# A change to a kernel

A Trainium2 kernel in Tile. Each change is traced through the code before it is run; then its result is given, and at the end why.

## The inputs

From the reference program:

~~~python
D_MODEL = 1024
BATCH = 1
SEQ = 256
DEPTH = 2
GRID_W = 64
CTX_LEN = 256
N_MIXERS = 4
N_CONV = len(range(0, DEPTH, N_MIXERS))
N_DIFF = len(range(1, DEPTH, N_MIXERS))
N_CHUNK = len(range(2, DEPTH, N_MIXERS))
N_SWA = len(range(3, DEPTH, N_MIXERS))
N_DENSE = len(range(0, DEPTH, 2))
N_MOE = len(range(1, DEPTH, 2))
HEAD_DIM = 64
ROPE_HALF = HEAD_DIM // 2
ROPE_BASE = 10000.0
Q_BLOCK = 128
DIFF_HEADS = D_MODEL // (2 * HEAD_DIM)
SWA_Q_HEADS = D_MODEL // HEAD_DIM
SWA_KV_HEADS = 4
SWA_GROUP = SWA_Q_HEADS // SWA_KV_HEADS
SWA_WINDOW = 128
CHUNK = 128
CM_WIDTH = 2 * D_MODEL
CM_GROUPS = 8
FFN_DIM = 2816
N_EXPERTS = 8
TOP_K = 2
MOE_BLOCK = 256
EPS = 1e-6
kernel_name = "hybrid_interleaved_diffusion_backbone"
~~~

The reference program's inputs, by name, type and shape:

~~~text
x: float32 [1, 256, 1024]
c: float32 [1, 1024]
ctx: float32 [1, 256, 1024]
c_ctx: float32 [1024]
ada_w: float32 [2, 1024, 6144]
ada_b: float32 [2, 6144]
norm_mix_g: float32 [2, 1024]
norm_ffn_g: float32 [2, 1024]
sc_in_w: float32 [1, 1024, 3072]
sc_conv_w: float32 [1, 3, 1024]
sc_out_w: float32 [1, 1024, 1024]
da_qkv_w: float32 [1, 1024, 3072]
da_out_w: float32 [1, 1024, 1024]
da_q_norm_g: float32 [1, 64]
da_k_norm_g: float32 [1, 64]
da_lambda: float32 [1, 4, 64]
da_sub_norm_g: float32 [1, 128]
cm_in_w: float32 [0, 1024, 4096]
cm_in_b: float32 [0, 4096]
cm_v_norm_g: float32 [0, 2048]
cm_ws: float32 [0, 8, 128, 128]
cm_bs: float32 [0, 8, 128]
cm_out_w: float32 [0, 2048, 1024]
sw_qkv_w: float32 [0, 1024, 1536]
sw_out_w: float32 [0, 1024, 1024]
sw_q_norm_g: float32 [0, 64]
sw_k_norm_g: float32 [0, 64]
sw_sink: float32 [0, 16]
ffn_w1: float32 [1, 1024, 2816]
ffn_w3: float32 [1, 1024, 2816]
ffn_w2: float32 [1, 2816, 1024]
moe_router_w: float32 [1, 1024, 8]
moe_router_b: float32 [1, 8]
moe_w1: float32 [1, 8, 1024, 2816]
moe_w3: float32 [1, 8, 1024, 2816]
moe_w2: float32 [1, 8, 2816, 1024]
~~~

## The kernel

This version passes the check below. Parts that the changes do not touch are left out, as marked.

~~~python
import math
from collections import deque
from contextlib import ExitStack
import numpy as np
import concourse.bass as bass
import concourse.tile as tile
from concourse import mybir
from concourse.masks import make_identity
from concourse._compat import with_exitstack
F32 = mybir.dt.float32
F32R = mybir.dt.float32r
BF16 = mybir.dt.bfloat16
AF = mybir.ActivationFunctionType
OP = mybir.AluOpType
AX = mybir.AxisListType
PSUM = bass.MemoryType.PSUM
P = 128
D = 1024
KT = D // P
T = 256
T2 = 2 * T
F = 2816
FT = F // P
EPS = 1e-6
U = 2048
B = U // P
GROUPS = (6, 8, 8)
ADA_PE = (0, 1, 3)
NE = 8
HV = (0, 63)
NCH = FT // 2
LAM = 0.8 - 0.6 * math.exp(-0.3)
class Loads:
    def __init__(self, nc, aps, slots):
        self.nc, self.aps, self.free, self.got, self.n = nc, aps, deque(slots), {}, 0
        self.short, self.until, self.limit = [], 0, len(aps)
    def advance(self, most=99):
        while self.free and self.n < self.limit and most:
            t = self.free.popleft()
            self.nc.sync.dma_start(t, self.aps[self.n])
            self.got[self.n] = t
            self.n += 1
            most -= 1
    def take(self, n):
        return self.got[n]
    def done(self, n):
        t = self.got.pop(n)
        if all(t is not x for x in self.short) or self.n < self.until:
            self.free.append(t)
        self.advance()
class Parts:
    def __init__(self, nc, loads, engines, slots):
        self.nc, self.loads, self.engines, self.free = nc, loads, engines, deque(slots)
        self.got, self.n, self.cur, self.spent, self.left, self.holding = {}, 0, 0, [], [], False
        self.limit, self.last_use = len(loads.aps), None
    def pump(self, most=99, between=None):
        while self.free and self.n in self.loads.got and self.n < self.limit and most:
            raw = self.loads.take(self.n)
            hi, lo = self.free.popleft()
            for c0, es in self.engines(self.n):
                if self.n in HV:
                    self.nc.vector.tensor_copy(hi[:, c0], raw[:, c0])
                else:
                    self.nc.scalar.copy(hi[:, c0], raw[:, c0])
                if between is not None:
                    between()
                for engine, c in es:
                    engine.tensor_tensor(out=lo[:, c], in0=raw[:, c], in1=hi[:, c].bitcast(F32), op=OP.subtract)
            self.loads.done(self.n)
            self.got[self.n] = hi, lo
            self.n += 1
            most -= 1
    def unit(self):
        if not self.holding:
            self.release()
        if self.cur not in self.got:
            self.pump()
        self.spent.append(self.cur)
        self.cur += 1
        return self.got[self.cur - 1]
    def __next__(self):
        if not self.left:
            hi, lo = self.unit()
            self.left = [(hi[:, b * P:(b + 1) * P], lo[:, b * P:(b + 1) * P]) for b in reversed(range(B))]
        return self.left.pop()
    def __iter__(self):
        return self
    def release(self, most=99):
        self.holding = False
        keep = [self.spent.pop()] if self.left else []
        for n in self.spent:
            self.free.append(self.got.pop(n))
        self.spent = keep
        self.pump(most)
    def give(self, n):
        for u in self.spent[:n]:
            t = self.got.pop(u)
            if t[0] is not self.last_use:
                self.free.append(t)
        self.spent = self.spent[n:]
        self.holding = bool(self.spent)
        self.pump(1)
@with_exitstack
def backbone(ctx: ExitStack, tc: tile.TileContext, i, out, stage=9):
    nc = tc.nc
    V, A, PE, PO = nc.vector, nc.scalar, nc.tensor, nc.gpsimd
    ctx.enter_context(tc.manual_schedule())
    const = ctx.enter_context(tc.tile_pool(name="const", bufs=1, reuse_waits="tile"))
    sm = ctx.enter_context(tc.tile_pool(name="sm", bufs=2, reuse_waits="tile"))
    held, temp = ExitStack(), ExitStack()
    p0 = held.enter_context(tc.tile_pool(name="p0", bufs=1, reuse_waits="tile"))
    tp = temp.enter_context(tc.tile_pool(name="tp", bufs=1, reuse_waits="tile"))
    def raw_slots(pool, n, name):
        return [pool.tile([P, U], F32, name=f"{name}{k}") for k in range(n)]
    def part_slots(pool, n, name):
        return [(pool.tile([P, U], F32R, name=f"{name}h{k}"), pool.tile([P, U], F32R, name=f"{name}l{k}")) for k in range(n)]
    units = [i["w0"][u] for u in range(49)] + [i["w1"][u] for u in range(16)]
    for e in range(NE):
        for c in range(NCH):
            units += [i["moe"][e, 3 * c], i["moe"][e, 3 * c + 1]]
            if e or c:
                e0, c0 = (e, c - 1) if c else (e - 1, NCH - 1)
                units.append(i["moe"][e0, 3 * c0 + 2])
    units.append(i["moe"][NE - 1, 3 * NCH - 1])
    ada_slots = raw_slots(const, 2, "ra")
    raws = raw_slots(const, 3, "rw")
    loads = Loads(nc, units, raws)
    ALL = slice(None)
    def engines(u):
        if u >= 69:
            return [(c, [(V, c)]) for c in (slice(0, 1024), slice(1024, U))]
        return [(ALL, [(V, ALL)])]
    slots = part_slots(const, 3, "w")
    parts = Parts(nc, loads, engines, slots)
    aloads = Loads(nc, [i["ada"][l, u] for l in range(2) for u in range(24)], ada_slots)
    def mm3(ps, wh, wl, xh, xl, first, last):
        PE.matmul(ps, wh, xh, start=first, stop=False)
        PE.matmul(ps, wh, xl, start=False, stop=False)
        PE.matmul(ps, wl, xh, start=False, stop=last)
    def mm(ps, w, hi, lo, c=slice(None), between=None):
        w = iter(w)
        for k in range(len(hi)):
            mm3(ps, *next(w), hi[k][:, c], lo[k][:, c], k == 0, k == len(hi) - 1)
            if k == 7 and between is not None:
                between()
    def half(s):
        return slice(s * T, (s + 1) * T)
    early = ExitStack()
    ctxp = early.enter_context(tc.tile_pool(name="ctxp", bufs=1, side="right", reuse_waits="tile"))
    cb = ctxp.tile([P, 2, D], F32, name="cb")
    cbf = cb.rearrange("p s d -> p (s d)")
    cT = p0.tile([P, KT, 2], F32, name="cT")
    xall = [pool.tile([P, KT, T], F32, name=f"x{n}") for n, pool in (("l", const), ("c", ctxp))]
    X = [[x[:, k] for k in range(KT)] for x in xall]
    adab = p0.tile([P, 2, 48], F32, name="adab")
    gain = p0.tile([P, 4, KT], F32, name="gain")
    convw = p0.tile([P, 3, KT], F32, name="convw")
    ones = const.tile([P, P], F32, name="ones")
    V.memset(ones, 1.0 / D)
    eps = const.tile([P, 1], F32, name="eps")
    V.memset(eps, EPS)
    one = const.tile([1, P], F32, name="one")
    V.memset(one, 1.0)
    ident = const.tile([P, P], F32, name="ident")
    make_identity(nc, ident)
    qkg = p0.tile([P, P], F32, name="qkg")
    rope = p0.tile([P, 2, 2, 2, 64], F32, name="rope")
    subg = const.tile([P, 1], F32, name="subg")
    nlam = const.tile([P, 1], F32, name="nlam")
    def attention_constants(p):
        nc.gpsimd.dma_start(qkg, i["qkg"].to_broadcast([P, P]))
        nc.gpsimd.dma_start(subg, i["subg"])
        tab = p.tile([P, 2, 2, 64], F32, name="tab")
        nc.gpsimd.dma_start(tab, i["rope"])
        lp = p.tile([P, 4, 64], F32, name="lp")
# ... lines 176 to 187 left out
        ld = p.tile([P, 2], F32, name="ld")
        for a in range(2):
            junk = p.tile([P, 64], F32, name="ljunk")
            V.scalar_tensor_tensor(junk, lp[:, 2 * a], 1.0, lp[:, 2 * a + 1], op0=OP.mult, op1=OP.mult, accum_out=ld[:, a:a + 1])
        A.activation(ld, ld, AF.Exp)
        V.tensor_tensor(out=nlam, in0=ld[:, 1:2], in1=ld[:, 0:1], op=OP.subtract)
        V.tensor_scalar(nlam, nlam, -LAM, None, op0=OP.add)
        yield
    def ada_end(l, u, m, src, ns=2):
        V.tensor_tensor(out=m[:, :, :ns], in0=src[:, :, :ns],
                        in1=adab[:, l, 2 * u:2 * u + 2, None].to_broadcast([P, 2, ns]), op=OP.add)
        if u % 12 < 8:
            g = gain[:, 2 * l + u // 12, u % 12:u % 12 + 1]
            V.tensor_scalar(m[:, 1, :ns], m[:, 1, :ns], 1.0, g, op0=OP.add, op1=OP.mult)
    def ada(l, u, ns=2):
        raw = aloads.take(24 * l + u)
        m = const.tile([P, 2, 2], F32, name=f"mod{l}_{u}")
        for a in range(2):
            for s in range(ns):
                junk = tp.tile([P, D], BF16, name="junk")
                V.scalar_tensor_tensor(junk, raw[:, a * D:(a + 1) * D], 1.0, cb[:, s], op0=OP.mult, op1=OP.mult,
                                       accum_out=m[:, a, s:s + 1])
        aloads.done(24 * l + u)
        ada_end(l, u, m, m, ns)
        return m
    def ada_pe(u):
        raw = aloads.take(u)
        ps = sps.tile([P, 2, 2], F32, name="st")
# ... lines 216 to 222 left out
        m = const.tile([P, 2, 2], F32, name=f"mod0_{u}")
        ada_end(0, u, m, ps)
        yield m
    class Squares:
        def __init__(self, pool=tp, bufs=5):
            self.acc, self.sq, self.pool, self.bufs = None, None, pool, bufs
        def put(self, x):
            new = self.pool.tile([P, T], F32, name="sq", bufs=self.bufs)
            A.activation(new, x, AF.Square)
            self.sum()
            self.sq = new
        def sum(self):
            if self.sq is not None:
                if self.acc is not None:
                    V.tensor_tensor(out=self.sq, in0=self.acc, in1=self.sq, op=OP.add)
                self.acc, self.sq = self.sq, None
            return self.acc
    def mean(acc, ps):
        PE.matmul(ps, ones, acc.sum(), start=True, stop=True)
        return ps
    def rstd(ps, s):
        rs = tp.tile([P, T], F32, name=f"rs{s}")
        A.activation(rs, ps, AF.Sqrt, bias=eps, scale=1.0)
        V.reciprocal(rs, rs)
        return rs
    def modulate(jobs):
        todo = deque()
        def low(s, t, m, hi, lo):
            V.scalar_tensor_tensor(lo[:, half(s)], t, m[:, 0, s:s + 1], hi[:, half(s)].bitcast(F32), op0=OP.add, op1=OP.subtract)
        for k, s, rs, m, hi, lo in jobs:
            t = tp.tile([P, T], F32, name="mt", bufs=5)
            V.scalar_tensor_tensor(t, X[s][k], m[:, 1, s:s + 1], rs, op0=OP.mult, op1=OP.mult)
            A.activation(hi[:, half(s)], t, AF.Identity, bias=m[:, 0, s:s + 1], scale=1.0)
            todo.append((s, t, m, hi, lo))
            if len(todo) > 2:
                low(*todo.popleft())
        for j in todo:
            low(*j)
    def gated(ps, k, g, s):
        V.scalar_tensor_tensor(X[s][k], ps, g[:, k % 2, s:s + 1], X[s][k], op0=OP.mult, op1=OP.add)
    nc.sync.dma_start(cT, i["cT"])
    start = ExitStack()
    pn = start.enter_context(tc.tile_pool(name="start", bufs=1, side="right", reuse_waits="tile"))
# ... lines 266 to 270 left out
    psc = pss.enter_context(tc.tile_pool(name="psc", bufs=1, space=PSUM, reuse_waits="tile"))
    sps = pss.enter_context(tc.tile_pool(name="pss", bufs=1, space=PSUM, reuse_waits="tile"))
    ps = [psc.tile([P, T2], F32, name=f"cb{n}") for n in range(4)]
    for n in range(4):
        PE.matmul(ps[n], one, crow[:, n * T2:(n + 1) * T2], start=True, stop=True)
    loads.limit = 1
# ... lines 277 to 281 left out
    loads.limit = 2
    loads.advance()
    aloads.advance(2)
    loads.limit = 3
# ... lines 286 to 291 left out
    def sums(s):
        c = sps.tile([P, 2], F32, name=f"st{s + 1}")
        acc = accs[s].sum()
        for t in range(2):
            PE.matmul(c[:, t:t + 1], acc[:, t * P:(t + 1) * P], ones[:, :1], start=True, stop=True)
        return c
    def root(c):
        r = sm.tile([P, 2], F32, name="col")
        A.activation(r, c, AF.Sqrt, bias=eps, scale=1.0)
        return r
    def spread_sums(s, r):
        V.reciprocal(r, r)
        pr = sps.tile([P, T], F32, name=f"st{s + 1}")
        for t in range(2):
            PE.matmul(pr[:, t * P:(t + 1) * P], r[:, t:t + 1].to_broadcast([P, P]), ident, start=True, stop=True)
        rs[s] = tp.tile([P, T], F32, name=f"rs{s}")
        A.copy(rs[s], pr)
# ... lines 309 to 321 left out
    def between():
        ms.append(next(run0))
        for s in range(2):
            spread_sums(s, r[s])
# ... lines 326 to 333 left out
    psp = l0.enter_context(tc.tile_pool(name="ps0", bufs=7, space=PSUM, reuse_waits="tile"))
    sps = l0.enter_context(tc.tile_pool(name="ps0s", bufs=1, space=PSUM, reuse_waits="tile"))
    def bank():
        return psp.tile([P, T2], F32, name="mm")
    def st():
        return sps.tile([P, T], F32, name="st")
    ah = [p0.tile([P, T2], F32R, name=f"ah{k}") for k in range(KT)]
    al = [p0.tile([P, T2], F32R, name=f"al{k}") for k in range(KT)]
    w = parts
    first = [bank() for _ in range(6)]
    def mod(k):
        modulate([(k, s, rs[s], ms[k], ah[k], al[k]) for s in range(2)])
    def main(k, between=None):
        for n, f in enumerate(first):
            mm3(f, *next(w), ah[k], al[k], k == 0, k == KT - 1)
            if n == 2 and between is not None:
                between()
# ... lines 351 to 354 left out
    parts.limit = 1
# ... lines 356 to 360 left out
    parts.limit = 2
# ... lines 362 to 370 left out
    parts.limit = 3
    parts.pump()
    loads.limit = len(units)
# ... lines 374 to 380 left out
    parts.limit = len(units)
# ... lines 382 to 386 left out
    with tc.tile_pool(name="sc", bufs=1, reuse_waits="tile") as pc:
        yp = [pc.tile([P, 2, T + 2], F32, name=f"yp{n}") for n in range(2)]
        for y in yp:
            V.memset(y, 0.0)
        uh = [pc.tile([P, T2], F32R, name=f"uh{k}") for k in range(KT)]
        ul = [pc.tile([P, T2], F32R, name=f"ul{k}") for k in range(KT)]
        def conv(j, cg, xv, bg):
            y = yp[j % 2]
            c = tp.tile([P, T2], F32, name="cs")
# ... lines 396 to 398 left out
            t = tp.tile([P, 2, T], F32, name="ct")
# ... lines 400 to 415 left out
        ps = [bank() for _ in range(4)]
# ... lines 417 to 424 left out
        def last_tiles(n, hi, lo, gates, acc, mods):
# ... lines 426 to 430 left out
            def norm(s):
                rs = rstd(mean(acc[s], st()), s)
                return [(k, s, rs, mods[k], ah[k], al[k]) for k in range(KT)]
            def add(f, m, s):
                gated(f[:, :T], m, gates[m // 2], s)
                acc[s].put(X[s][m])
# ... lines 437 to 460 left out
    with tc.tile_pool(name="ac", bufs=1, reuse_waits="tile") as pc, tc.tile_pool(name="ffn", bufs=9, reuse_waits="tile") as hp:
        consts = attention_constants(pc)
        def between():
            modulate(then())
            parts.pump(1)
        def h_tile():
            return hp.tile([P, T2], F32R, name="hh"), hp.tile([P, T2], F32R, name="hl")
        def ffn_act(p1, p3, h, c):
            g = tp.tile([P, T2], F32, name="cs")[:, c]
            A.activation(g, p1, AF.Silu)
            V.tensor_tensor(out=g, in0=p3, in1=g, op=OP.mult)
            A.copy(h[0][:, c], g)
            V.tensor_tensor(out=h[1][:, c], in0=g, in1=h[0][:, c].bitcast(F32), op=OP.subtract)
        h = [h_tile() for f in range(2)]
        ws = [[next(w) for k in range(2 * KT)] for f in range(2)]
# ... lines 476 to 513 left out
    if stage == 0:
# ... lines 515 to 517 left out
        held.close()
        early.close()
        for k in range(KT):
            nc.sync.dma_start(out[k][:, :T], X[0][k])
            nc.sync.dma_start(out[k][:, T:], X[1][k])
        return
    def bcast(col):
        return col.to_broadcast([P, P])
    def group(n, pr, ws, new):
        ps = [new() for _ in range(2)]
        for k in range(KT):
            if len(ws) == k // 4:
                ws.append(parts.unit())
            wh, wl = ws[k // 4]
            c = slice(k % 4 * T2, (k % 4 + 1) * T2)
            for p, t in zip(ps, (2 * pr, 2 * pr + 1)):
                tk = slice(t * P, (t + 1) * P)
                mm3(p, ah[k][:, tk], al[k][:, tk], wh[:, c], wl[:, c], k == 0, k == KT - 1)
            yield ps
    for k, q0 in enumerate(group(0, 0, [], bank)):
        if k == 1:
            parts.pump(1)
        elif k == 2:
            jobs = then()
        elif k == 5:
            parts.give(1)
            modulate(jobs)
    temp.close()
    early.close()
    on_right = ExitStack()
    moe = on_right.enter_context(tc.tile_pool(name="tm", bufs=1, side="right", reuse_waits="tile"))
    xt = moe.tile([P, 2, D], F32, name="xt")
    xf = moe.tile([P, KT, 2, P], F32, name="xf")
    wr = moe.tile([P, KT, NE], F32, name="wr")
    wrg = moe.tile([P, KT, NE], F32, name="wrg")
    br = moe.tile([1, NE], F32, name="br")
    shl = moe.tile([P, NE], F32, name="shl")
    nc.gpsimd.dma_start(wr, i["router"])
    nc.gpsimd.dma_start(br, i["router_b"])
    later = raw_slots(moe, 2, "rp")
    att = ExitStack()
    pa = att.enter_context(tc.tile_pool(name="at", bufs=1, side="right", reuse_waits="tile"))
    g1row = pa.tile([P, D], F32, name="g1row")
    qT = [later[0].rearrange("p (n j t) -> p n j t", n=2, j=4)[:, n] for n in range(2)]
    kT = [r.rearrange("p (j t) -> p j t", j=4) for r in ada_slots]
    flat = xall[0].rearrange("p k t -> p (k t)")
    vv = [[flat[:, t * T2:(t + 1) * T2] for t in range(4)], [later[1][:, t * T2:(t + 1) * T2] for t in range(4)]]
    proj = ExitStack()
    pq = proj.enter_context(tc.tile_pool(name="qkv", bufs=1, side="right", reuse_waits="tile"))
    def heads(a):
        return a.rearrange("p (h d) -> p h d", h=8)
    def qk_norm(ps, t, is_k):
        sq = pq.tile([P, T2], F32, name="qsq")
        A.activation(sq, ps, AF.Square)
        r = sm.tile([P, 8], F32, name="qr")
        V.tensor_reduce(r, heads(sq), axis=AX.X, op=OP.add)
        A.activation(r, r, AF.Sqrt, bias=eps, scale=1.0 / 64)
        V.reciprocal(r, r)
        x = pq.tile([P, T2], F32, name="qx", bufs=4)
        V.tensor_tensor(out=heads(x), in0=heads(ps), in1=r[:, :, None].to_broadcast([P, 8, 64]), op=OP.mult)
        if t >= 2:
            V.tensor_tensor(out=heads(x), in0=heads(x), in1=qkg[:, None, 64:].to_broadcast([P, 8, 64]), op=OP.mult)
            return x
        z = pq.tile([P, T2], F32, name="qz", bufs=2)
        xs = x.rearrange("p (h r b j) -> p h r b j", h=8, r=2, b=2)
        zs = z.rearrange("p (h r b j) -> p h r b j", h=8, r=2, b=2)
        rp = rope[:, is_k, 1, t].rearrange("p (r b j) -> p r b j", r=2, b=2)
        for r2 in range(2):
            for b in range(2):
                V.tensor_tensor(out=zs[:, :, r2, b], in0=xs[:, :, r2, 1 - b],
                                 in1=rp[:, None, r2, b].to_broadcast([P, 8, 16]), op=OP.mult)
        y = pq.tile([P, T2], F32, name="qy", bufs=2)
        V.tensor_tensor(out=heads(y), in0=heads(x), in1=rope[:, is_k, 0, t, None].to_broadcast([P, 8, 64]), op=OP.mult)
        return x, y, z
    def qk_end(a):
        if isinstance(a, tuple):
            x, y, z = a
            V.tensor_tensor(out=x, in0=y, in1=z, op=OP.add)
            return x
        return a
    def flip(x, t, dst):
        pt = bank()
        for j in range(4):
            PE.transpose(pt[:, j * P:(j + 1) * P], x[:, j * P:(j + 1) * P], ident)
        A.copy(dst[:, :, t * P:(t + 1) * P], pt.rearrange("p (n t) -> p n t", n=4))
    def gate_row(u, row, new):
        for n in range(2):
            pt = new()
            for k in range(4):
                f = 4 * n + k
                PE.matmul(pt[:, k * P:(k + 1) * P], bcast(mod1[u + f // 2][:, f % 2, 0:1]), ident, start=True, stop=True)
            A.copy(row[:, n * T2:(n + 1) * T2], pt)
    def rows():
        for k4 in range(0, KT, 4):
            for t in range(2):
                pt = bank()
                for k in range(4):
                    PE.transpose(pt[:, k * P:(k + 1) * P], X[0][k4 + k][:, t * P:(t + 1) * P], ident)
                A.copy(xt[:, t, k4 * P:(k4 + 4) * P], pt)
            yield
        gate_row(8, g1row, bank)
        yield
        pt = bank()[:, :NE]
        for k in range(KT):
            PE.matmul(pt, bcast(mod1[12 + k][:, 0, 0:1]), wr[:, k], start=k == 0, stop=False)
            PO.tensor_scalar(wrg[:, k], wr[:, k], mod1[12 + k][:, 1, 0:1], None, op0=OP.mult)
        PE.matmul(pt, one, br, start=False, stop=True)
        A.copy(shl, pt)
        yield
    order = [(1, 0), (2, 0), (2, 1), (3, 0), (3, 1), (4, 0), (4, 1)]
    prev, flips, extra = (0, 0, q0), deque(), rows()
    ws = []
    for n, pr in order:
        if pr == 0:
            parts.release()
            parts.holding = n > 1
            ws = []
        xs = []
        for k, ps in enumerate(group(n, pr, ws, bank)):
            pn_, ppr, pps = prev
            if pn_ < 4:
                if k in (1, 2):
                    xs.append(qk_norm(pps[k - 1], 2 * ppr + k - 1, pn_ > 1))
                elif k in (3, 4):
                    xs[k - 3] = qk_end(xs[k - 3])
                    flips.append((xs[k - 3], 2 * ppr + k - 3, qT[pn_] if pn_ < 2 else kT[pn_ - 2]))
            elif k in (1, 2):
                A.copy(vv[pn_ - 4][2 * ppr + k - 1], pps[k - 1])
            if k > 5 and (len(flips) > 2 or pr and n == 4):
                flip(*flips.popleft())
            if k == 5 and pr:
                parts.give(1)
            if k in (3, 5) and n > 1:
                next(extra, None)
        prev = n, pr, ps
    for t in range(2):
        A.copy(vv[0][2 + t], ps[t])
    proj.close()
    l0.close()
    pss = att.enter_context(tc.tile_pool(name="pss", bufs=2, space=PSUM, reuse_waits="tile"))
    psw = att.enter_context(tc.tile_pool(name="psw", bufs=1, space=PSUM, reuse_waits="tile"))
    pso = att.enter_context(tc.tile_pool(name="pso", bufs=1, space=PSUM, reuse_waits="tile"))
    psf = att.enter_context(tc.tile_pool(name="psf", bufs=2, space=PSUM, reuse_waits="tile"))
    aw = att.enter_context(tc.tile_pool(name="aw", bufs=1, side="right", reuse_waits="tile"))
    onh, onl = (aw.tile([P, 2, 8, P], F32R, name=f"on{n}") for n in range(2))
    oo = [xf[:, :, t] for t in range(2)]
    ss = aw.tile([P, 2, 8], F32, name="ss")
    z0 = aw.tile([P, 2, 8], F32, name="z0")
    heads16 = [(h, t) for t in range(2) for h in range(8)]
    S, E, WT = {}, {}, {}
    def scores(m):
        h, t = heads16[m]
        n, j = h // 4, h % 4
        ps = S[m] = pss.tile([P, 2, T2], F32, name="sc")
        for a in range(2):
            r = slice(64 * a, 64 * a + 64)
            PE.matmul(ps[:, a], qT[n][r, j, t * P:(t + 1) * P], kT[n][r, j], start=True, stop=True)
    def top(m):
        mx = sm.tile([P, 2], F32, name="mx")
        V.tensor_reduce(mx, S[m], axis=AX.X, op=OP.max)
        V.tensor_scalar(mx, mx, -0.125, None, op0=OP.mult)
        return mx
    def soft(m, mx):
        h, t = heads16[m]
        e = E[m] = aw.tile([P, 2, T2], F32, name="e", bufs=3)
        z1 = sm.tile([P, 1], F32, name="z1")
        for a in range(2):
            A.activation(e[:, a], S[m][:, a], AF.Exp, bias=mx[:, a:a + 1], scale=0.125,
                         accum_out=z1 if a else z0[:, t, h:h + 1])
        return z1
    def weigh(m, z1):
        h, t = heads16[m]
        r = sm.tile([P, 1], F32, name="zr")
        V.reciprocal(r, z1)
        V.scalar_tensor_tensor(r, z0[:, t, h:h + 1], nlam, r, op0=OP.mult, op1=OP.mult)
        V.scalar_tensor_tensor(E[m][:, 0], E[m][:, 1], r, E[m][:, 0], op0=OP.mult, op1=OP.add)
    def turn(m):
        pt = psw.tile([P, T2], F32, name="wt")
        for b in range(4):
            PE.transpose(pt[:, b * P:(b + 1) * P], E[m][:, 0, b * P:(b + 1) * P], ident)
        WT[m] = aw.tile([P, T2], F32, name="wT", bufs=3)
        A.copy(WT[m], pt)
    def value(m):
        h, t = heads16[m]
        ps = pso.tile([P, P], F32, name="o")
        for b in range(4):
            PE.matmul(ps, WT[m][:, b * P:(b + 1) * P], vv[h // 4][b][:, h % 4 * P:(h % 4 + 1) * P], start=b == 0, stop=b == 3)
        junk = aw.tile([P, P], F32, name="ojunk")
        A.activation(junk, ps, AF.Square, accum_out=ss[:, t, h:h + 1])
        A.copy(oo[t][:, h], ps)
    def subnorm(t, h0, h1):
        c = (slice(None), t, slice(h0, h1))
        q = sm.tile([P, 8], F32, name="sq8")[:, :h1 - h0]
        V.tensor_tensor(out=q, in0=z0[c], in1=z0[c], op=OP.mult)
        V.scalar_tensor_tensor(q, q, EPS * P, ss[c], op0=OP.mult, op1=OP.add)
        A.activation(q, q, AF.Sqrt, scale=1.0 / P)
        V.reciprocal(q, q)
        V.tensor_tensor(out=oo[t][:, h0:h1], in0=oo[t][:, h0:h1], in1=q[:, :, None].to_broadcast([P, h1 - h0, P]), op=OP.mult)
    def sub_t(t, h0, h1):
        pt = psw.tile([P, T2], F32, name="wt").rearrange("p (h q) -> p h q", h=4)[:, :h1 - h0]
        for h in range(h0, h1):
            PE.transpose(pt[:, h - h0], oo[t][:, h], ident)
        A.activation(onh[:, t, h0:h1], pt, AF.Identity, scale=subg)
        V.scalar_tensor_tensor(onl[:, t, h0:h1], pt, subg, onh[:, t, h0:h1].bitcast(F32), op0=OP.mult, op1=OP.subtract)
    wo = []
    def outp(ps, t, h, ns=range(2)):
        wh, wl = wo[h // 2]
        for n in ns:
            c = slice(h % 2 * D + n * T2, h % 2 * D + (n + 1) * T2)
            mm3(ps[n], onh[:, t, h], onl[:, t, h], wh[:, c], wl[:, c], h == 0, h == 7)
    def filler():
        parts.release(1)
        parts.holding = True
        ws = []
        for pr in range(2):
            for k, ps in enumerate(group(5, pr, ws, lambda: psf.tile([P, T2], F32, name="mm"))):
                if k == 2:
                    parts.pump(1)
                yield
            for t in range(2):
                A.copy(vv[1][2 * pr + t], ps[t])
    def routing(p):
        iota = p.tile([P, 2, P], F32, name="iota")
        PO.iota(iota.rearrange("p a s -> p (a s)"), pattern=[[1, 2 * P]], base=1, channel_multiplier=0,
                allow_small_or_imprecise_dtypes=True)
        tri = p.tile([P, P], BF16, name="tri")
        PO.memset(tri, 1.0)
        PO.affine_select(out=tri, in_=tri, pattern=[[1, P]], compare_op=OP.is_gt, fill=0.0, base=0, channel_multiplier=-1)
        onesb = p.tile([P, P], BF16, name="onesb")
        PO.memset(onesb, 1.0)
        low = p.tile([P, NE, NE], F32, name="low")
        PO.memset(low, 1.0)
        PO.affine_select(out=low, in_=low, pattern=[[1, NE], [-1, NE]], compare_op=OP.is_gt, fill=0.0, base=0, channel_multiplier=0)
        f = {n: p.tile([P, 2, NE], F32, name=n) for n in ("lg", "rank", "posp", "gate")}
        f["sel"] = p.tile([P, 2, NE], BF16, name="sel")
        f["gt"], f["eq"] = (p.tile([P, NE, NE], F32, name=n) for n in ("gt", "eq"))
        f["ms"], f["mx"] = (p.tile([P, 2], F32, name=n) for n in ("ms", "mx"))
        f["ms2"] = p.tile([P, 2, 2], F32, name="ms2")
        f["cnt"] = p.tile([P, 1 + NE], F32, name="cnt")
        f["cnti"] = p.tile([P, 1 + NE], mybir.dt.int32, name="cnti")
        return f | {"iota": iota, "tri": tri, "onesb": onesb, "low": low}
    fill, zs = filler(), {}
    out0 = None
    more = ExitStack()
    for m in range(19):
        if m < 16:
            scores(m)
        if 0 <= m - 3:
            value(m - 3)
        if 0 <= m - 2 < 16:
            turn(m - 2)
        if m < 16:
            mx = top(m)
        if 0 <= m - 1 < 16:
            weigh(m - 1, zs.pop(m - 1))
        if m < 16:
            zs[m] = soft(m, mx)
        if m < 6:
            for _ in range(3 if m < 5 else 2):
                next(fill, None)
        if m == 6:
            parts.release(1)
            held.close()
            pm = more.enter_context(tc.tile_pool(name="more", bufs=1, reuse_waits="tile"))
            parts.free.extend(part_slots(pm, 1, "x"))
            parts.last_use, xlo = parts.free[-1]
            parts.holding = True
            nh, nl = ([pm.tile([P, D], F32R, name=n), parts.last_use[:, c * D:(c + 1) * D]] for c, n in enumerate(("nh", "nl")))
            small = routing(pm)
            oh = [pm.tile([P, 2, P], F32R, name=f"oh{t}") for t in range(2)]
        if m in (7, 8, 9):
            parts.pump(1)
        if m == 11:
            subnorm(0, 0, 8)
        if m == 13:
            sub_t(0, 0, 4)
        if m == 14:
            sub_t(0, 4, 8)
        if m == 14:
            wo = [parts.unit() for _ in range(4)]
            out0 = [psf.tile([P, T2], F32, name="mm") for _ in range(2)]
        if m > 14:
            outp(out0, 0, m - 14 - 1)
        loads.free.extend({11: ada_slots[:1], 14: [flat], 15: ada_slots[1:] + later[:1], 18: later[1:]}.get(m, []))
        loads.advance()
        if m == 17:
            subnorm(1, 0, 6)
    subnorm(1, 6, 8)
    sub_t(1, 0, 4)
    for h in range(18 - 14, 8):
        outp(out0, 0, h)
    r = small
    def residual(t, n, ps):
        c = slice(n * T2, (n + 1) * T2)
        y = aw.tile([P, T2], F32, name="wT", bufs=3)
        V.tensor_tensor(out=y, in0=ps, in1=g1row[:, c], op=OP.mult)
        V.tensor_tensor(out=xt[:, t, c], in0=xt[:, t, c], in1=y, op=OP.add)
    def route_x(t, n):
        pt = pss.tile([P, 2, T2], F32, name="sc")[:, 0]
        for k in range(4):
            PE.transpose(pt[:, k * P:(k + 1) * P], xt[:, t, (4 * n + k) * P:(4 * n + k + 1) * P], ident)
        V.tensor_copy(xf[:, 4 * n:4 * n + 4, t], pt.rearrange("p (k q) -> p k q", k=4))
        junk = aw.tile([P, T2], F32, name="wT", bufs=3)
        A.activation(junk, xt[:, t, n * T2:(n + 1) * T2], AF.Square, accum_out=r["ms2"][:, t, n:n + 1])
    def route_n(t):
        ms = r["ms"][:, t:t + 1]
        V.tensor_tensor(out=ms, in0=r["ms2"][:, t, 0:1], in1=r["ms2"][:, t, 1:2], op=OP.add)
        A.activation(ms, ms, AF.Sqrt, bias=eps, scale=1.0 / D)
        V.reciprocal(ms, ms)
        A.activation(nh[t], xt[:, t], AF.Identity, scale=ms)
    def route_l(t):
        ms = r["ms"][:, t:t + 1]
        for n in range(2):
            c = slice(n * T2, (n + 1) * T2)
            V.scalar_tensor_tensor(nl[t][:, c], xt[:, t, c], ms, nh[t][:, c].bitcast(F32), op0=OP.mult, op1=OP.subtract)
    lps = {}
    def logits(t, n):
        if n == 0:
            lps[t] = pso.tile([P, NE], F32, name="o")
        for k in range(4 * n, 4 * n + 4):
            PE.matmul(lps[t], xf[:, k, t], wrg[:, k], start=k == 0, stop=k == KT - 1)
    def route(t):
        lg, sel = r["lg"][:, t], r["sel"]
        V.scalar_tensor_tensor(lg, lps[t], r["ms"][:, t:t + 1], shl, op0=OP.mult, op1=OP.add)
        by, of = lg[:, None].to_broadcast([P, NE, NE]), lg[:, :, None].to_broadcast([P, NE, NE])
        V.tensor_tensor(out=r["eq"], in0=by, in1=of, op=OP.is_equal)
        V.tensor_tensor(out=r["gt"], in0=by, in1=of, op=OP.is_gt)
        V.tensor_tensor(out=r["eq"], in0=r["eq"], in1=r["low"], op=OP.mult)
        V.tensor_tensor(out=r["gt"], in0=r["gt"], in1=r["eq"], op=OP.add)
        V.tensor_reduce(r["rank"][:, t], r["gt"], axis=AX.X, op=OP.add)
        V.tensor_scalar(sel[:, t], r["rank"][:, t], 2.0, None, op0=OP.is_lt)
        pp = pso.tile([P, NE], F32, name="o")
# ... lines 850 to 852 left out
        V.scalar_tensor_tensor(r["posp"][:, t], pp, 1.0, sel[:, t], op0=OP.add, op1=OP.mult)
    def onehot(t, pr, part):
        for n in range(2):
            e = 2 * pr + n
            V.tensor_scalar(oh[t][:, n], r["iota"][:, part], r["posp"][:, t, e:e + 1], None, op0=OP.is_equal)
# ... lines 858 to 860 left out
    out1 = pss.tile([P, 2, T2], F32, name="sc")
# ... lines 862 to 894 left out
    for _ in range(2):
# ... lines 896 to 900 left out
    px = fin.enter_context(tc.tile_pool(name="px", bufs=1, side="right", reuse_waits="tile"))
# ... lines 902 to 904 left out
    def gates():
        lg, mx, sel = r["lg"], r["mx"], r["sel"]
        pp = psg.tile([P, NE], F32, name="g")
# ... lines 908 to 910 left out
        V.tensor_reduce(mx, lg, axis=AX.X, op=OP.max)
        V.tensor_tensor(out=lg, in0=lg, in1=mx[:, :, None].to_broadcast([P, 2, NE]), op=OP.subtract)
        A.activation(lg, lg, AF.Exp)
        V.tensor_tensor(out=lg, in0=lg, in1=sel, op=OP.mult)
        V.tensor_reduce(mx, lg, axis=AX.X, op=OP.add)
        V.reciprocal(mx, mx)
        V.tensor_tensor(out=r["gate"], in0=lg, in1=mx[:, :, None].to_broadcast([P, 2, NE]), op=OP.mult)
        V.tensor_reduce(r["cnt"][:, 0:1], r["cnt"][:, 1:], axis=AX.X, op=OP.max)
        V.tensor_copy(r["cnti"], r["cnt"])
    def gather():
        xs = [[xlo[:, b * D:(b + 1) * D].rearrange("p (k s) -> p k s", k=KT) for b in range(2)],
              [px.tile([P, KT, P], F32R, name=f"xs{b}", bufs=2) for b in range(2)]]
        late = None
        def low(x, k):
            for n in range(2):
                V.tensor_tensor(out=xs[n][1][:, k], in0=x[:, n], in1=xs[n][0][:, k].bitcast(F32), op=OP.subtract)
        for k in range(KT):
            ps = psg.tile([P, T], F32, name="g")
# ... lines 929 to 932 left out
            x = px.tile([P, 2, P], F32, name="gx", bufs=2)
# ... lines 934 to 943 left out
    def returns(pr):
        ps = psg.tile([P, 2, T], F32, name="g")
# ... lines 946 to 948 left out
        back = px.tile([P, 2, T], F32R, name="back")
        A.copy(back, ps)
        ps = psg.tile([P, 2], F32, name="g")
# ... lines 952 to 955 left out
        gs = px.tile([P, 2], F32, name="gs", bufs=2)
        V.tensor_copy(gs, ps)
        return back, gs
    def up(ps, xs, h, w, ks=range(4)):
        for k in ks:
            c = slice(k * T2, (k + 1) * T2)
            mm3(ps, xs[0][:, 4 * h + k], xs[1][:, 4 * h + k], w[0][:, c], w[1][:, c], h == k == 0, h == 1 and k == 3)
    def act(ps):
        g = px.tile([P, T], F32, name="ga")
        A.activation(g, ps[:, :T], AF.Silu)
        V.tensor_tensor(out=g, in0=ps[:, T:], in1=g, op=OP.mult)
        return g
    def hidden(g):
        pt = pst.tile([P, T], F32, name="ht")
        for f in range(2):
            PE.transpose(pt[:, f * P:(f + 1) * P], g[:, f * P:(f + 1) * P], ident)
        hh = px.tile([P, T], F32R, name="hh")
        hl = px.tile([P, T], F32R, name="hl")
        A.copy(hh, pt)
        V.tensor_tensor(out=hl, in0=pt, in1=hh.bitcast(F32), op=OP.subtract)
        return hh, hl
    def down(y, h, w, first, last):
        for f, n in ((0, 0), (1, 0), (0, 1), (1, 1)):
            b = slice(f * P, (f + 1) * P)
            c = slice(f * D + n * T2, f * D + (n + 1) * T2)
            mm3(y[n], h[0][:, b], h[1][:, b], w[0][:, c], w[1][:, c], first and f == 0, last and f == 1)
    def weighted(y, g):
        yh, yl = ([px.tile([P, T2], F32R, name=f"{a}{n}") for n in range(2)] for a in ("yh", "yl"))
        for n in range(2):
            A.activation(yh[n], y[n], AF.Identity, scale=g)
        for n in range(2):
            V.scalar_tensor_tensor(yl[n], y[n], g, yh[n].bitcast(F32), op0=OP.mult, op1=OP.subtract)
        return list(zip(yh, yl))
    def spread(n, w, back):
        for k in range(4 * n, 4 * n + 4, 2):
            ps = psg.tile([P, 2, T], F32, name="g")
            for j in range(2):
                c = slice((k + j) % 4 * P, ((k + j) % 4 + 1) * P)
                for b in range(2):
                    PE.matmul(ps[:, j], w[b][:, c], back, start=b == 0, stop=b == 1)
            for j in range(2):
                x = xf[:, k + j].rearrange("p t q -> p (t q)")
                V.scalar_tensor_tensor(x, ps[:, j], mod1[20 + k // 2][:, j, 0:1], x, op0=OP.mult, op1=OP.add)
    def write(n):
        for k in range(0, 4, 2):
            nc.sync.dma_start(out[n][:, k * T:(k + 2) * T], xf[:, 4 * n + k:4 * n + k + 2].rearrange("p k t q -> p (k t q)"))
    psg = fin.enter_context(tc.tile_pool(name="psg", bufs=2, space=PSUM, reuse_waits="tile"))
    psy = fin.enter_context(tc.tile_pool(name="psy", bufs=1, space=PSUM, reuse_waits="tile"))
    psh = fin.enter_context(tc.tile_pool(name="psh", bufs=2, space=PSUM, reuse_waits="tile"))
    pst = fin.enter_context(tc.tile_pool(name="pst", bufs=2, space=PSUM, reuse_waits="tile"))
    def acc():
        return [psy.tile([P, T2], F32, name=f"y{n}") for n in range(2)]
# ... lines 1008 to 1010 left out
    parts.holding = True
    last, res, parted = None, None, deque()
    for e in range(NE):
        for c in range(NCH):
            n, pr = e % 2, e // 2
            ps = psh.tile([P, T2], F32, name="h13")
# ... lines 1017 to 1060 left out
    _, count = nc.values_load_multi_w_load_instructions(r["cnti"][:1], min_val=0, max_val=T,
                                                        skip_runtime_bounds_check_because="counts of 256 tokens")
    with tc.If(count[0] > P):
        for e in range(NE):
            with tc.If(count[1 + e] > P):
# ... lines 1066 to 1072 left out
                for c in range(NCH):
# ... lines 1074 to 1080 left out
                    ps = psh.tile([P, T2], F32, name="h13")
# ... lines 1082 to 1091 left out
def _tiles(w):
    k, m = w.shape
    return w.reshape(k // P, P, m // P, P).transpose(2, 0, 1, 3)
def _units(blocks):
    n = len(blocks) // B
    return np.ascontiguousarray(blocks.reshape(n, B, P, P).transpose(0, 2, 1, 3)).reshape(n, P, U)
# ... lines 1098 to 1104 left out
    order = pair + list(range(16, 24)) + [24 + p for p in pair] + list(range(40, 48))
# ... lines 1106 to 1125 left out
    qkv = a["da_qkv_w"][0].reshape(2, 4, P, 6, T2).transpose(3, 0, 2, 1, 4).reshape(12, P, U)
# ... lines 1127 to 1144 left out
def kernel(**inputs):
    import concourse.bacc as bacc
    from concourse.bass_utils import run_bass_kernel_spmd
    arrays = lay_out(inputs)
    nc = bacc.Bacc("TRN2", target_bir_lowering=False, num_devices=1)
    args = {n: nc.dram_tensor(n, v.shape, mybir.dt.from_np(v.dtype), kind="ExternalInput").ap() for n, v in arrays.items()}
    y = nc.dram_tensor("y", (2, P, D), F32, kind="ExternalOutput").ap()
    with tile.TileContext(nc) as tc:
        backbone(tc, args, y)
    r = run_bass_kernel_spmd(nc, [arrays], core_ids=[0])
    return np.ascontiguousarray(r.results[0]["y"].reshape(2, P, 4, T).transpose(3, 0, 2, 1)).reshape(1, T, D)
~~~

## The check

Each version is built for the chip and then run in the instruction-level simulator with its race detector on. The run must end, and the outputs must be finite and agree with the reference within bounds. A version can fail by a data race, a semaphore race, a deadlock, NaN or inf, wrong values, a read of memory that it has not written, or a refusal by the build. The simulator fills memory that was never written with NaN and refuses most reads of bytes that still belong to an earlier tile. Tile gives a tile its slot at its first write; tiles of one tag take their slots in the order in which the code first writes them, while other ready work may be reordered; a deadlock over slots is found when the kernel is built.

## Change 1, to the kernel above

~~~diff
--- before.py
+++ after.py
@@ -114,7 +114,7 @@
         return [pool.tile([P, U], F32, name=f"{name}{k}") for k in range(n)]
     def part_slots(pool, n, name):
         return [(pool.tile([P, U], F32R, name=f"{name}h{k}"), pool.tile([P, U], F32R, name=f"{name}l{k}")) for k in range(n)]
-    units = [i["w0"][u] for u in range(49)] + [i["w1"][u] for u in range(16)]
+    units = [i["w0"][u] for u in range(49)] + [i["w1"][2 * n + u] for n in (0, 2, 4, 1, 3, 5, 6, 7) for u in range(2)]
     for e in range(NE):
         for c in range(NCH):
             units += [i["moe"][e, 3 * c], i["moe"][e, 3 * c + 1]]
@@ -523,24 +523,32 @@
         return
     def bcast(col):
         return col.to_broadcast([P, P])
-    def group(n, pr, ws, new):
-        ps = [new() for _ in range(2)]
-        for k in range(KT):
-            if len(ws) == k // 4:
-                ws.append(parts.unit())
-            wh, wl = ws[k // 4]
-            c = slice(k % 4 * T2, (k % 4 + 1) * T2)
-            for p, t in zip(ps, (2 * pr, 2 * pr + 1)):
-                tk = slice(t * P, (t + 1) * P)
-                mm3(p, ah[k][:, tk], al[k][:, tk], wh[:, c], wl[:, c], k == 0, k == KT - 1)
-            yield ps
-    for k, q0 in enumerate(group(0, 0, [], bank)):
-        if k == 1:
-            parts.pump(1)
-        elif k == 2:
+    after = deque()
+    def follow():
+        for a in list(after):
+            if next(a, after) is after:
+                after.remove(a)
+    def project(n, ts, new):
+        ws = []
+        for t in ts:
+            ps = new()
+            tk = slice(t * P, (t + 1) * P)
+            for k in range(KT):
+                if len(ws) == k // 4:
+                    ws.append(parts.unit())
+                wh, wl = ws[k // 4]
+                c = slice(k % 4 * T2, (k % 4 + 1) * T2)
+                mm3(ps, ah[k][:, tk], al[k][:, tk], wh[:, c], wl[:, c], k == 0, k == KT - 1)
+                if t == ts[0] and k == 2:
+                    parts.pump(1)
+                elif t == ts[-1] and k == 5:
+                    parts.give(1)
+                yield t, k, ps
+    q0 = {}
+    for t, k, q0[t] in project(0, (0, 1), bank):
+        if t == 0 and k == 4:
             jobs = then()
-        elif k == 5:
-            parts.give(1)
+        elif t == 1 and k == 3:
             modulate(jobs)
     temp.close()
     early.close()
@@ -563,43 +571,61 @@
     flat = xall[0].rearrange("p k t -> p (k t)")
     vv = [[flat[:, t * T2:(t + 1) * T2] for t in range(4)], [later[1][:, t * T2:(t + 1) * T2] for t in range(4)]]
     proj = ExitStack()
-    pq = proj.enter_context(tc.tile_pool(name="qkv", bufs=1, side="right", reuse_waits="tile"))
+    pq = proj.enter_context(tc.tile_pool(name="qkv", bufs=1, reuse_waits="tile"))
     def heads(a):
         return a.rearrange("p (h d) -> p h d", h=8)
-    def qk_norm(ps, t, is_k):
+    def normed(n, t, ps, new):
+        is_k = n // 2
         sq = pq.tile([P, T2], F32, name="qsq")
         A.activation(sq, ps, AF.Square)
-        r = sm.tile([P, 8], F32, name="qr")
-        V.tensor_reduce(r, heads(sq), axis=AX.X, op=OP.add)
-        A.activation(r, r, AF.Sqrt, bias=eps, scale=1.0 / 64)
-        V.reciprocal(r, r)
-        x = pq.tile([P, T2], F32, name="qx", bufs=4)
+        yield
+        r, m, e = (pq.tile([P, 8], F32, name=f"q{a}", bufs=2) for a in "rme")
+        V.tensor_reduce(m, heads(sq), axis=AX.X, op=OP.add)
+        V.tensor_scalar(m, m, 1.0 / 64, EPS, op0=OP.mult, op1=OP.add)
+        V.tensor_scalar(r, m, -0.5, None, op0=OP.pow)
+        V.scalar_tensor_tensor(e, m, -0.5, r, op0=OP.mult, op1=OP.mult)
+        V.tensor_tensor(out=e, in0=e, in1=r, op=OP.mult)
+        V.scalar_tensor_tensor(r, e, 1.5, r, op0=OP.add, op1=OP.mult)
+        yield
+        x = pq.tile([P, T2], F32, name="qx", bufs=3)
         V.tensor_tensor(out=heads(x), in0=heads(ps), in1=r[:, :, None].to_broadcast([P, 8, 64]), op=OP.mult)
+        yield
         if t >= 2:
             V.tensor_tensor(out=heads(x), in0=heads(x), in1=qkg[:, None, 64:].to_broadcast([P, 8, 64]), op=OP.mult)
-            return x
-        z = pq.tile([P, T2], F32, name="qz", bufs=2)
-        xs = x.rearrange("p (h r b j) -> p h r b j", h=8, r=2, b=2)
-        zs = z.rearrange("p (h r b j) -> p h r b j", h=8, r=2, b=2)
-        rp = rope[:, is_k, 1, t].rearrange("p (r b j) -> p r b j", r=2, b=2)
-        for r2 in range(2):
+        else:
+            z, y = (pq.tile([P, T2], F32, name=a) for a in ("qz", "qy"))
+            xs = x.rearrange("p (h r b j) -> p h r b j", h=8, r=2, b=2)
+            zs = z.rearrange("p (h r b j) -> p h r b j", h=8, r=2, b=2)
+            rp = rope[:, is_k, 1, t].rearrange("p (r b j) -> p r b j", r=2, b=2)
             for b in range(2):
-                V.tensor_tensor(out=zs[:, :, r2, b], in0=xs[:, :, r2, 1 - b],
-                                 in1=rp[:, None, r2, b].to_broadcast([P, 8, 16]), op=OP.mult)
-        y = pq.tile([P, T2], F32, name="qy", bufs=2)
-        V.tensor_tensor(out=heads(y), in0=heads(x), in1=rope[:, is_k, 0, t, None].to_broadcast([P, 8, 64]), op=OP.mult)
-        return x, y, z
-    def qk_end(a):
-        if isinstance(a, tuple):
-            x, y, z = a
+                V.tensor_tensor(out=zs[:, :, :, b], in0=xs[:, :, :, 1 - b],
+                                in1=rp[:, None, :, b].to_broadcast([P, 8, 2, 16]), op=OP.mult)
+            yield
+            V.tensor_tensor(out=heads(y), in0=heads(x), in1=rope[:, is_k, 0, t, None].to_broadcast([P, 8, 64]), op=OP.mult)
             V.tensor_tensor(out=x, in0=y, in1=z, op=OP.add)
-            return x
-        return a
-    def flip(x, t, dst):
-        pt = bank()
+        for _ in range(5):
+            yield
+        dst = kT[n - 2] if is_k else qT[n]
+        pt = new()
         for j in range(4):
             PE.transpose(pt[:, j * P:(j + 1) * P], x[:, j * P:(j + 1) * P], ident)
         A.copy(dst[:, :, t * P:(t + 1) * P], pt.rearrange("p (n t) -> p n t", n=4))
+    def kept(n, t, ps):
+        A.copy(vv[n - 4][t], ps)
+        yield
+    def projections(ns, new, flips):
+        for n in ns:
+            ts = range(2 if n < 2 else 4)
+            parts.release(1)
+            parts.holding = True
+            for t, k, ps in project(n, ts, new):
+                follow()
+                if k == KT - 1:
+                    after.append(normed(n, t, ps, flips) if n < 4 else kept(n, t, ps))
+                yield
+        while after:
+            follow()
+            yield
     def gate_row(u, row, new):
         for n in range(2):
             pt = new()
@@ -624,46 +650,22 @@
         PE.matmul(pt, one, br, start=False, stop=True)
         A.copy(shl, pt)
         yield
-    order = [(1, 0), (2, 0), (2, 1), (3, 0), (3, 1), (4, 0), (4, 1)]
-    prev, flips, extra = (0, 0, q0), deque(), rows()
-    ws = []
-    for n, pr in order:
-        if pr == 0:
-            parts.release()
-            parts.holding = n > 1
-            ws = []
-        xs = []
-        for k, ps in enumerate(group(n, pr, ws, bank)):
-            pn_, ppr, pps = prev
-            if pn_ < 4:
-                if k in (1, 2):
-                    xs.append(qk_norm(pps[k - 1], 2 * ppr + k - 1, pn_ > 1))
-                elif k in (3, 4):
-                    xs[k - 3] = qk_end(xs[k - 3])
-                    flips.append((xs[k - 3], 2 * ppr + k - 3, qT[pn_] if pn_ < 2 else kT[pn_ - 2]))
-            elif k in (1, 2):
-                A.copy(vv[pn_ - 4][2 * ppr + k - 1], pps[k - 1])
-            if k > 5 and (len(flips) > 2 or pr and n == 4):
-                flip(*flips.popleft())
-            if k == 5 and pr:
-                parts.give(1)
-            if k in (3, 5) and n > 1:
-                next(extra, None)
-        prev = n, pr, ps
     for t in range(2):
-        A.copy(vv[0][2 + t], ps[t])
-    proj.close()
+        after.append(normed(0, t, q0[t], bank))
+    extra = rows()
+    for k, _ in enumerate(projections((2, 4), bank, bank)):
+        if k % 6 == 5:
+            next(extra, None)
     l0.close()
     pss = att.enter_context(tc.tile_pool(name="pss", bufs=2, space=PSUM, reuse_waits="tile"))
     psw = att.enter_context(tc.tile_pool(name="psw", bufs=1, space=PSUM, reuse_waits="tile"))
     pso = att.enter_context(tc.tile_pool(name="pso", bufs=1, space=PSUM, reuse_waits="tile"))
     psf = att.enter_context(tc.tile_pool(name="psf", bufs=2, space=PSUM, reuse_waits="tile"))
     aw = att.enter_context(tc.tile_pool(name="aw", bufs=1, side="right", reuse_waits="tile"))
-    onh, onl = (aw.tile([P, 2, 8, P], F32R, name=f"on{n}") for n in range(2))
     oo = [xf[:, :, t] for t in range(2)]
     ss = aw.tile([P, 2, 8], F32, name="ss")
     z0 = aw.tile([P, 2, 8], F32, name="z0")
-    heads16 = [(h, t) for t in range(2) for h in range(8)]
+    heads16 = [(4 * n + j, t) for n in range(2) for t in range(2) for j in range(4)]
     S, E, WT = {}, {}, {}
     def scores(m):
         h, t = heads16[m]
@@ -725,17 +727,6 @@
         for n in ns:
             c = slice(h % 2 * D + n * T2, h % 2 * D + (n + 1) * T2)
             mm3(ps[n], onh[:, t, h], onl[:, t, h], wh[:, c], wl[:, c], h == 0, h == 7)
-    def filler():
-        parts.release(1)
-        parts.holding = True
-        ws = []
-        for pr in range(2):
-            for k, ps in enumerate(group(5, pr, ws, lambda: psf.tile([P, T2], F32, name="mm"))):
-                if k == 2:
-                    parts.pump(1)
-                yield
-            for t in range(2):
-                A.copy(vv[1][2 * pr + t], ps[t])
     def routing(p):
         iota = p.tile([P, 2, P], F32, name="iota")
         PO.iota(iota.rearrange("p a s -> p (a s)"), pattern=[[1, 2 * P]], base=1, channel_multiplier=0,
@@ -756,27 +747,31 @@
         f["cnt"] = p.tile([P, 1 + NE], F32, name="cnt")
         f["cnti"] = p.tile([P, 1 + NE], mybir.dt.int32, name="cnti")
         return f | {"iota": iota, "tri": tri, "onesb": onesb, "low": low}
-    fill, zs = filler(), {}
+    fill, zs = projections((1, 3, 5), lambda: psf.tile([P, T2], F32, name="mm"), lambda: psw.tile([P, T2], F32, name="wt")), {}
     out0 = None
     more = ExitStack()
+    def pull(n):
+        for _ in range(n):
+            next(fill, None)
     for m in range(19):
         if m < 16:
             scores(m)
-        if 0 <= m - 3:
-            value(m - 3)
-        if 0 <= m - 2 < 16:
-            turn(m - 2)
+        pull(3)
         if m < 16:
             mx = top(m)
         if 0 <= m - 1 < 16:
             weigh(m - 1, zs.pop(m - 1))
         if m < 16:
             zs[m] = soft(m, mx)
-        if m < 6:
-            for _ in range(3 if m < 5 else 2):
-                next(fill, None)
-        if m == 6:
+        if 0 <= m - 3:
+            value(m - 3)
+        pull(3)
+        if 0 <= m - 2 < 16:
+            turn(m - 2)
+        pull(2 if m < 10 else 99)
+        if m == 10:
             parts.release(1)
+            proj.close()
             held.close()
             pm = more.enter_context(tc.tile_pool(name="more", bufs=1, reuse_waits="tile"))
             parts.free.extend(part_slots(pm, 1, "x"))
@@ -785,26 +780,27 @@
             nh, nl = ([pm.tile([P, D], F32R, name=n), parts.last_use[:, c * D:(c + 1) * D]] for c, n in enumerate(("nh", "nl")))
             small = routing(pm)
             oh = [pm.tile([P, 2, P], F32R, name=f"oh{t}") for t in range(2)]
-        if m in (7, 8, 9):
+            po = att.enter_context(tc.tile_pool(name="on", bufs=1, reuse_waits="tile"))
+            onh, onl = (po.tile([P, 2, 8, P], F32R, name=f"on{n}") for n in range(2))
+        if m in (11, 12, 13):
             parts.pump(1)
-        if m == 11:
+        if m == 14:
             subnorm(0, 0, 8)
-        if m == 13:
-            sub_t(0, 0, 4)
-        if m == 14:
-            sub_t(0, 4, 8)
-        if m == 14:
             wo = [parts.unit() for _ in range(4)]
             out0 = [psf.tile([P, T2], F32, name="mm") for _ in range(2)]
-        if m > 14:
-            outp(out0, 0, m - 14 - 1)
-        loads.free.extend({11: ada_slots[:1], 14: [flat], 15: ada_slots[1:] + later[:1], 18: later[1:]}.get(m, []))
+        if m == 15:
+            sub_t(0, 0, 4)
+            sub_t(0, 4, 8)
+        if m > 15:
+            for h in range(2 * (m - 16), 2 * (m - 15)):
+                outp(out0, 0, h)
+        loads.free.extend({7: ada_slots[:1], 10: [flat], 15: ada_slots[1:] + later[:1], 18: later[1:]}.get(m, []))
         loads.advance()
         if m == 17:
             subnorm(1, 0, 6)
     subnorm(1, 6, 8)
     sub_t(1, 0, 4)
-    for h in range(18 - 14, 8):
+    for h in range(6, 8):
         outp(out0, 0, h)
     r = small
     def residual(t, n, ps):
~~~

### Trace

1. The diff, in order.
- `units`: the `w1` units are taken in the order n = 0, 2, 4, 1, 3, 5, 6, 7.
- `group` becomes `project` (one PSUM tile per t, `ws` kept over the ts), with the deque `after` and `follow`.
- Pool `qkv` moves from right to left. `qk_norm`/`qk_end`/`flip` become the generator `normed`. Tags: qsq 1 buffer, qr/qm/qe 2, qx 3 (was 4), qz and qy 1 each (were 2).
- `projections((2, 4))` runs before attention and `projections((1, 3, 5))` inside it as `fill`.
- `onh`, `onl` go to the new left pool `on` at m = 10. `heads16` is reordered, and value/turn/soft are reordered.
- The ends of `proj` and `held`, the pumps, `subnorm`, `sub_t`, `outp` and the raw slot returns change times.

2. Do the weight units match their use? `i["w1"][2 * n + u]` gives 0,1, 4,5, 8,9, 2,3, 6,7, 10,11, 12..15. The code consumes n = 0; then 2, 4; then 1, 3, 5; then four `wo` units. That agrees, and the total is still 16.

3. Does `project` free weights too early? For n = 2, `parts.release(1)` is followed by `parts.holding = True`. Units are taken at t = 0, k = 0 and k = 4. `give(1)` comes at t = 3, k = 5, when only `ws[1]` is still read (k = 4..7), so unit 0 is safe to refill. The last unit is returned at the next n's `release(1)`. For n = 0, `holding` is set in left-out lines. The previous `give(1)` at k = 5 also needed unit 1 kept, and the new times are compatible with that state.

4. Is X[0] overwritten before `rows` reads it? `vv[0]` lies over `flat`, which is X[0]. `rows` advances at k = 5, 11, 17, 23 of the enumeration, and the X[0] transposes are in the first two. n = 2 takes 32 steps, so n = 4 first writes `vv[0]` after step 40. Closed.

5. Are q, k and v there before use? The tail `while after: follow()` finishes vv[0] before `l0.close()`; qT[0] and kT[0] are finished earlier, in the main loop. `fill` takes 8 steps per m: n = 1 is steps 1..16, n = 3 is 17..48, n = 5 is 49..80. The last kT[1] tile is appended at 48 and ends within ten further steps, near 58. `scores(8)` comes after 64. `pull(99)` at m = 10 writes the last vv[1] before `value(8)` at m = 11. Closed by the counts.

6. Raw slot returns: kT[0] is last read by `scores(7)`, returned at 7. vv[0] is last read by `value(7)` at m = 10, returned at 10 after `value`. kT[1] and qT end with `scores(15)`, returned at 15. vv[1] ends with `value(15)` at m = 18, returned at 18. All hold.

7. PSUM in attention: sc 2 banks × 2, wt 1, o 1, mm 2, making 8, the count the Trainium skill gives. A `psf` tile is read for the last time at the third `follow`, and its slot is wanted again eight steps after it was finished. `wt` is filled and copied inside one step by `turn`, by the flip in `normed`, and by `sub_t`. Closed.

8. E has 3 buffers. At trip m, `soft(m)` writes E[m] while E[m-2] and E[m-1] are alive, and E[m-3] was turned in trip m-1. WT likewise: `value(m-3)` precedes `turn(m-2)`. S: `soft(m-2)` is past before `scores(m)`. Closed.

9. The norm arithmetic: m = mean + EPS, r = m^-0.5, e = -0.5·m·r·r, r = (e + 1.5)·r. This is one Newton step and is right. The four-dimensional views for z have shape [P, 8, 2, 16] on both sides, and the rope term broadcasts over 8. The operands are in SBUF, apart from `ps`, the single PSUM tensor input for x. Legal.

10. The left stack: `temp` closes, `pq` opens over `held`, `proj.close()` precedes `held.close()`, then `more` opens and `on` above it. The order nests. qkv needs about 12 KiB where `tp` was, and `onh`/`onl` need 16 KiB on the side that `held` leaves. No total can be formed from the printed lines.

11. Do the single buffers of `normed` suffice? In steady state one normed tile is appended every 8 steps, z is written at its fourth `follow` and read at its fifth. One buffer is enough there. The start differs:
`for t in range(2): after.append(normed(0, t, q0[t], bank))`
puts two generators in the deque together, and `follow` advances both by one stage per call. Call them a0 and a1.
- Follow 1: A writes sq0, then sq1. With one qsq slot, sq1 waits for the `tensor_reduce` of sq0, which is on V at follow 2. V is not blocked by A's wait, so this alone resolves if engines advance independently.
- Follow 2: r, m, e have two buffers. Fine.
- Follow 3: x0, x1 out of three. Fine.
- Follow 4: a0 takes t = 0 < 2, so it writes `zs[:, :, :, b]` of z0 twice on V and yields. Then a1, t = 1, writes z1, also on V.
- Follow 5: a0 writes y0 and runs `V.tensor_tensor(out=x, in0=y, in1=z, op=OP.add)`, the only read of z0.

12. Can z1 get a slot? `z, y = (pq.tile([P, T2], F32, name=a) for a in ("qz", "qy"))` names no `bufs`, and the pool has `bufs=1`. z1's first write therefore needs z0 released. z0 is released after its last accessor, the add of follow 5. That add stands behind z1's writes on the same engine, V. The kernel enters `tc.manual_schedule()`, so the written order is the order of V's stream. The Trainium skill says VectorE's queue is strict FIFO. z1's write waits on the add, and the add waits behind z1's write: a cycle. The replaced code held two such pairs at once too, but with `bufs=2` for qz and qy.

13. Could a reordering avoid it? Only if the scheduler lifted a0's y write and add over z1's writes. They are ready work, so this stays as doubt, but it goes against the hand-written order. qy is written and read inside one stage, so it adds no cycle.

14. Weighing. Data order, indices, weight units, PSUM slots and slot returns close. The one fault is qz with one buffer while the two n = 0 tiles go in lockstep. It is met at the fourth `follow`, on every run, and is a slot cycle that would be found when the kernel is built. Space on the left is a lesser doubt. The forecast is a deadlock.

Verdict before the run: it deadlocks (chance of passing: 14 in 100).

### Result

The version deadlocked.

~~~text
DeadlockException: Deadlock detected!
Tile qz_4455 (needed by I-4457, InstTensorTensor from kernel.py::601) is waiting for a slot of tag 'qz' (without tag= or offset=, a tile's tag is its name) of pool 'qkv' (bufs=1); all of that tag's slots are held by qz_4451.
If the tiles on a line above must be live at the same time, raise bufs= for their tag or give some of them another tag.
  line 1148, in kernel: with tile.TileContext(nc) as tc:
~~~

## Trying a fix

Steps 11 and 12 found this fault: qz_4455 is z1, qz_4451 is z0, and I-4457 is z1's first write in pool `qkv` (bufs=1). A repair must issue z0's last read before that write. Dropping the dividing `yield` does so without more space.

~~~diff
--- before.py
+++ after.py
@@ -601,5 +601,4 @@
                 V.tensor_tensor(out=zs[:, :, :, b], in0=xs[:, :, :, 1 - b],
                                 in1=rp[:, None, :, b].to_broadcast([P, 8, 2, 16]), op=OP.mult)
-            yield
             V.tensor_tensor(out=heads(y), in0=heads(x), in1=rope[:, is_k, 0, t, None].to_broadcast([P, 8, 64]), op=OP.mult)
             V.tensor_tensor(out=x, in0=y, in1=z, op=OP.add)
~~~

z0 is written and read to its end in follow 4 before the second generator writes z1, so one qz buffer suffices, as for qy. The rotated tiles reach their transpose at follow 9 instead of 10; x is held for less time and no tile grows. qsq drains because the reduce of sq0 does not wait for sq1. A race or a later slot cycle hidden behind the deadlock remains possible, as do left-out lines that set `holding`. Chance of passing: 77 in 100.

The patched version was refused by the build.

~~~text
DOES NOT COMPILE: (TensorScalarPtr: I-4428)Source Kernel "kernel:"File "kernel.py",line 585 [INTERNAL_ERROR] [NCC_IXCG864] ISA check failed
 6# 0x000055A3C4FA659B in bin/walrus_driver
[cut]
~~~

### A second try, on top of the first

The first try's deadlock is gone: the message names no slot, and the build now refuses something that the deadlock hid. I-4428 is a TensorScalarPtr at line 585 of `kernel.py`. Counting from `flat`, line 571 by the diff's hunk header, 585 is `V.tensor_scalar(r, m, -0.5, None, op0=OP.pow)`, which the change brought in. Line 584 has the same form with mult and add and is not named. The message is cut and gives no reason beyond the ISA check, so the power operation is the likely part refused. No other printed line uses `OP.pow`. A repair must supply m^-0.5 by operations that the passing kernel already uses: a `Sqrt` activation followed by `V.reciprocal`. The Newton lines can stay, since they take any close seed.

~~~diff
--- before.py
+++ after.py
@@ -583,5 +583,6 @@
         V.tensor_reduce(m, heads(sq), axis=AX.X, op=OP.add)
         V.tensor_scalar(m, m, 1.0 / 64, EPS, op0=OP.mult, op1=OP.add)
-        V.tensor_scalar(r, m, -0.5, None, op0=OP.pow)
+        A.activation(r, m, AF.Sqrt)
+        V.reciprocal(r, r)
         V.scalar_tensor_tensor(e, m, -0.5, r, op0=OP.mult, op1=OP.mult)
         V.tensor_tensor(out=e, in0=e, in1=r, op=OP.mult)
~~~

m already holds mean plus EPS, so square root and reciprocal give the same seed. In the opening pair A runs sq0, sq1, root0, root1; sq1 waits only for the reduce of sq0, which stands on V before the wait for root0, so qsq makes no cycle. The step gives up its independence of A and may bring table switches between Exp and Sqrt. A second refused instruction behind the cut remains the main risk, with the three-dimensional rope views next. Chance of passing: 80 in 100.

The patched version passed the check.

The patched version passes, though it was not run on a chip. The patch cures the slot cycle and the build refusal. The first hunk alone got past the deadlock; the second was run only with it.

The patch gives up the stage break between z's write and its read, and puts the root back on the Scalar engine. Whether the Newton lines are still needed is not shown. The run does not say why `OP.pow` was refused.

Four statements need correcting. "Line 584 has the same form" is false: it has two scalars and two operations, where line 585 passes `None`. "sq1 waits only for the reduce of sq0" is false too: it also reads `q0[1]`, so it waits for those matmuls. "A repair must issue z0's last read before that write" is too strict: a second "qz" buffer, which the message offers and which was not run, would also give z1 a slot without waiting for that read. "A repair must supply m^-0.5 by operations that the passing kernel already uses" is too strict as well: it needs operations that the build accepts, and those of the passing kernel are one choice.

## Why change 1 failed

The rule that decides the deadlock, from the message and the code, is that one slot cannot serve two live tiles. Under `tc.manual_schedule()`, a tile's last reader must not stand, in the written order of one engine or through waits between engines, behind the write that waits for its slot. Before the change, `bufs=2` on "qz" protected these lines, because two z tiles were live at once there too.

The second fault is of another kind. Correct arithmetic is not enough: each instruction must also pass the build's ISA check. The runs bear out that the power instruction, as written, does not, since replacing that line alone took the version from refusal to passing. The replaced code took its root with a `Sqrt` activation and `V.reciprocal`, so the question did not arise there.

On a chip. The build stops while the instructions are being ordered, so no program exists and nothing reaches a chip.

The trace in hindsight. The forecast of a deadlock was right, and by the true cause. Steps 11 and 12 decided it.

Step 9 is false in its last word, "Legal": the power instruction was refused once the deadlock no longer hid it. Step 14 is therefore false in "the one fault".

Step 5 is false in one place: the last `kept` is appended at step 80, the last step of m = 9, and writes the last vv[1] at step 81, in the first `pull(3)` of m = 10 and not in `pull(99)`. It is still before `value(8)`, so that finding stands.

The doubt of step 13, whether a reordering could avoid the cycle, is settled: it did not. The space doubt of step 10 is settled by the patched version, which keeps the change's pools and buffer counts and passes. Step 3 rested on left-out lines for `holding`; the pass shows no fault there.

To carry over. When generators are advanced in lockstep by one queue and a tag's buffers are cut, run the first trips where several enter together, not only the steady state, and count live tiles between first write and last read on each engine's written order, with the waits between engines. Check apart from that whether each newly used operation is one the build accepts: a deadlock can hide a refusal.
